# A change to a kernel

A Trainium2 kernel in Tile for eight cores. Each change is traced through the code before it is run; then its result is given, and at the end why.

## The inputs

From the reference program:

~~~python
D_MODEL = 1024
BATCH = 1
SEQ = 512
DEPTH = 1
NORM_EPS = 1e-6
CHUNK = 128
N_BRANCHES = 2
GMLP_WIDTH = D_MODEL
GMLP_GROUPS = 8
GMLP_GROUP_DIM = GMLP_WIDTH // GMLP_GROUPS
SSM_EXPAND = 2
D_INNER = SSM_EXPAND * D_MODEL
HEAD_DIM = 64
N_SSM_HEADS = D_INNER // HEAD_DIM
N_SSM_GROUPS = 8
HEADS_PER_GROUP = N_SSM_HEADS // N_SSM_GROUPS
D_STATE = 128
CONV_WIDTH = 4
CONV_DIM = D_INNER + 2 * N_SSM_GROUPS * D_STATE
SSM_NORM_GROUP = D_INNER // N_SSM_GROUPS
D_FF = 4 * D_MODEL
IN_PROJ_DIM = 2 * GMLP_WIDTH + D_INNER + CONV_DIM + N_SSM_HEADS + N_BRANCHES * D_MODEL
_SPLITS = tuple(np.cumsum([2 * GMLP_WIDTH, D_INNER, CONV_DIM, N_SSM_HEADS]).tolist())
kernel_name = "hybrid_gmlp_ssd_gated_block"
_first_inputs = setup_float32
_narrow_inputs = setup_float32
~~~

The reference program's inputs, by name, type and shape, before any split over the cores:

~~~text
x: bfloat16 [1, 512, 1024]
norm_mix_g: bfloat16 [1, 1024]
w_in: bfloat16 [1, 1024, 10272]
conv_w: bfloat16 [1, 4, 1, 4096]
conv_b: bfloat16 [1, 4096]
dt_bias: bfloat16 [1, 32]
a_log: bfloat16 [1, 32]
d_skip: bfloat16 [1, 32]
ssm_norm_g: bfloat16 [1, 2048]
v_norm_g: bfloat16 [1, 1024]
v_norm_b: bfloat16 [1, 1024]
w_spatial: bfloat16 [1, 8, 128, 128]
b_spatial: bfloat16 [1, 8, 128]
b_gates: bfloat16 [1, 2048]
w_proj_a: bfloat16 [1, 1024, 1024]
w_proj_b: bfloat16 [1, 2048, 1024]
w_out: bfloat16 [1, 1024, 1024]
norm_mlp_g: bfloat16 [1, 1024]
w_mlp_up: bfloat16 [1, 1024, 4096]
w_mlp_down: bfloat16 [1, 4096, 1024]
norm_final_g: bfloat16 [1024]
~~~

## The kernel

This version passes the check below.

~~~python
from concourse import bass, mybir
F32 = mybir.dt.float32
BF = mybir.dt.bfloat16
ACTF = mybir.ActivationFunctionType
OP = mybir.AluOpType
ALL = ("core_a", "core_b", "hbm")
EPS = 1e-6
NC4 = 4
def input_shard_spec():
    return {
        "dt_bias": (None, ALL),
        "a_log": (None, ALL),
        "d_skip": (None, ALL),
        "ssm_norm_g": (None, ALL),
        "v_norm_g": (None, ALL),
        "v_norm_b": (None, ALL),
        "w_spatial": (None, ALL, None, None),
        "b_spatial": (None, ALL, None),
        "w_proj_a": (None, None, ALL),
        "w_proj_b": (None, None, ALL),
        "w_out": (None, None, ALL),
        "w_mlp_up": (None, None, ALL),
        "w_mlp_down": (None, ALL, None),
    }
def kernel(tc, ins, outs):
    nc = tc.nc
    out = outs[0]
    pid = nc.partition_id()
    with (
        tc.sbuf_pool(name="sb", bufs=1) as sb,
        tc.sbuf_pool(name="wk", bufs=2) as wk,
        tc.psum_pool(name="ps", bufs=1) as ps,
        tc.manual_schedule(),
    ):
        def S(name, shape, dt=BF, tag=None):
            return sb.tile(shape, dt, name=name, tag=tag or name)
        def W(name, shape, dt=F32, bufs=None):
            return wk.tile(shape, dt, name=name, tag=name, bufs=bufs or 2)
        cnt = [0]
        def P(shape, dt=F32, tag="ps", bufs=6):
            cnt[0] += 1
            return ps.tile(shape, dt, name=f"ps{cnt[0]}", tag=tag, bufs=bufs)
        def Q(shape, dt=F32):
            return P(shape, dt, "q", 2)
        mm = nc.tensor.matmul
        V = nc.vector
        A = nc.scalar.activation
        G = nc.gpsimd
        C4 = range(4)
        xn = [S(f"xn{c}", [128, 1024]) for c in C4]
        xT = S("xT", [128, 8, 512])
        wz = S("wz", [128, 8, 256])
        wv = S("wv", [128, 8, 132])
        wc = S("wc", [128, 8, 512])
        wu = S("wu", [128, 8, 128])
        wg = S("wg", [128, 8, 256])
        xsl = S("xsl", [128, 4, 128])
        wpa = S("wpa", [128, 8, 128])
        wpb = S("wpb", [128, 16, 128])
        wo = S("wo", [128, 8, 128])
        wup = S("wup", [128, 8, 512])
        wdn = S("wdn", [128, 4, 1024])
        wsp = S("wsp", [128, 128])
        vra = S("vra", [20, 128])
        vrb = S("vrb", [15, 128])
        vr0 = S("vr0", [8, 128])
        small = S("small", [128, 8])
        vb_bc = S("vb_bc", [128, 128])
        bs_bc = S("bs_bc", [128, 128])
        gF = S("gF", [64, 256])
        vst = S("vst", [128, 8], F32)
        vall = S("vall", [128, 8, 8], F32)
        yaT = S("yaT", [128, 512])
        ya_all = S("ya_all", [128, 8, 512])
        ybT = [S(f"ybT{c}", [128, 2, 128]) for c in C4]
        yb_all = [S(f"yb_all{c}", [128, 8, 2, 128]) for c in C4]
        mT = [S(f"mT{c}", [128, 128]) for c in C4]
        m_all = [S(f"m_all{c}", [128, 8, 128]) for c in C4]
        x2T = [S(f"x2T{c}", [128, 128]) for c in C4]
        x2_all = [S(f"x2_all{c}", [128, 8, 128]) for c in C4]
        recv = [S(f"recv{c}", [128, 1024]) for c in range(3)]
        recv3 = [S(f"recv3{n}", [128, 768 - 512 * n]) for n in range(2)]
        fin = [S(f"fin{c}", [64, 256]) for c in C4]
        fin_all = [S(f"fin_all{c}", [64, 8, 256]) for c in C4]
        ident = S("ident", [128, 128])
        onesb = S("onesb", [128, 128])
        U = S("U", [128, 128])
        SU = S("SU", [128, 128])
        epst = S("epst", [128, 1], F32)
        nhalf = S("nhalf", [128, 4], F32)
        warm = S("warm", [128, 256])
        xc = S("xc", [128, 4, 516])
        aneg = S("aneg", [128, 4], F32)
        dume = S("dume", [128, 4], F32)
        x2d = ins["x"][0]
        win = ins["w_in"][0]
        cw = ins["conv_w"][0, :, 0, :]
        cb = ins["conv_b"][0]
        def wslice(off, n):
            return win[:, bass.ds(pid * n + off, n)].rearrange("(ko p) n -> p ko n", p=128)
        def rows(v):
            return v.rearrange("(a b) -> a b", b=128)
        def kpn(w):
            return w.rearrange("(k p) n -> p k n", p=128)
        L_ = nc.sync.dma_start
        M_ = nc.scalar.dma_start
        V.memset(warm[:], 1.0)
        V.memset(nhalf[:], -0.5)
        M_(out=xn[0][:], in_=x2d[0:128, :])
        M_(out=xn[1][:], in_=x2d[128:256, :])
        M_(out=vr0[:], in_=rows(ins["norm_mix_g"][0]))
        A(dume[:], nhalf[:], ACTF.Exp)
        wzs = wslice(2048, 256)
        for h in range(2):
            L_(out=wz[:, 4 * h:4 * h + 4, :], in_=wzs[:, 4 * h:4 * h + 4, :])
        for c in (2, 3):
            L_(out=xn[c][:], in_=x2d[c * 128:(c + 1) * 128, :])
        L_(out=wv[:, :, 0:128], in_=wslice(1024, 128))
        L_(out=wv[:, :, 128:132], in_=wslice(8192, 4))
        L_(out=small[:, 4:8], in_=ins["a_log"][0].partition_broadcast(128))
        L_(out=small[:, 0:4], in_=ins["dt_bias"][0].partition_broadcast(128))
        L_(out=wu[:], in_=wslice(0, 128))
        L_(out=wc[:, :, 256:384], in_=wslice(6144, 128))
        L_(out=wc[:, :, 384:512], in_=wslice(7168, 128))
        L_(out=wc[:, :, 0:256], in_=wslice(4096, 256))
        L_(out=wsp[:], in_=ins["w_spatial"][0, 0])
        L_(out=vb_bc[:], in_=ins["v_norm_b"][0].partition_broadcast(128))
        L_(out=bs_bc[:], in_=ins["b_spatial"][0, 0].partition_broadcast(128))
        L_(out=vrb[0:8, :], in_=rows(ins["norm_mlp_g"][0]))
        L_(out=vrb[8:10, :], in_=rows(ins["ssm_norm_g"][0]))
        L_(out=vrb[10:11, :], in_=ins["v_norm_g"][:, :])
        L_(out=vrb[11:13, :], in_=ins["b_gates"][0].rearrange("(t n) -> t n", t=2)[:, bass.ds(pid * 128, 128)])
        L_(
            out=vrb[13:15, :].rearrange("o (h p) -> o h p", p=64),
            in_=ins["d_skip"][0].rearrange("(q h) -> q h", h=2).unsqueeze(2).to_broadcast([2, 2, 64]),
        )
        L_(out=wg[:, :, 0:128], in_=wslice(8224, 128))
        L_(out=wg[:, :, 128:256], in_=wslice(9248, 128))
        G.memset(onesb[:], 1.0)
        G.affine_select(out=ident[:], in_=onesb[:], compare_op=OP.is_equal, fill=0.0, base=0, pattern=[[-1, 128]], channel_multiplier=1)
        G.dma_start(out=vra[0:4, :], in_=cw[:, bass.ds(pid * 256, 128)])
        G.dma_start(out=vra[4:8, :], in_=cw[:, bass.ds(pid * 256 + 128, 128)])
        G.dma_start(out=vra[8:12, :], in_=cw[:, bass.ds(pid * 128 + 2048, 128)])
        G.dma_start(out=vra[12:16, :], in_=cw[:, bass.ds(pid * 128 + 3072, 128)])
        G.dma_start(out=vra[16:18, :], in_=rows(cb[bass.ds(pid * 256, 256)]))
        G.dma_start(out=vra[18:20, :], in_=cb[2048:4096].rearrange("(t n) -> t n", t=2)[:, bass.ds(pid * 128, 128)])
        V.memset(epst[:], EPS)
        V.memset(xc[:, :, 0:3], 0.0)
        G.affine_select(out=U[:], in_=onesb[:], compare_op=OP.is_ge, fill=0.0, base=0, pattern=[[1, 128]], channel_multiplier=-1)
        G.affine_select(out=SU[:], in_=onesb[:], compare_op=OP.is_ge, fill=0.0, base=-1, pattern=[[-1, 128]], channel_multiplier=1)
        def rsqrt(dst, src, scale, n):
            V.tensor_scalar(dst, src, scale, EPS, OP.mult, OP.add)
            G.tensor_tensor(dst, dst, nhalf[0:dst.shape[0], 0:n], OP.pow)
        def bc3(ap, a, b):
            return ap.unsqueeze(2).to_broadcast([128, a, b])
        def rr(c):
            return slice(c * 128, (c + 1) * 128)
        with tc.collective(
            replica_groups=[list(range(8))],
            shared_outs=[vall[:], ya_all[:]] + [t[:] for t in yb_all + m_all + x2_all + recv + recv3 + fin_all],
            sems=24,
        ) as cc:
            sem = iter(cc.sems)
            def send(dst, src, **pat):
                s = next(sem)
                inc = cc.remote_dma_broadcast_einops(dst, src, remote_sem=s, **pat)
                cc.wait_inc(s, inc, acquire=[dst])
            wps_ = Q([128, 256])
            def warmup(n):
                for _ in range(n):
                    mm(wps_[:], warm[:, 0:128], warm[:], start=True, stop=True)
            warmup(11)
            sel = S("sel", [128, 4, 16, 4])
            s16 = S("s16", [128, 16], F32)
            s4 = S("s4", [64, 16], F32)
            pairm = S("pairm", [64, 64], F32)
            V.memset(sel[:], 0.0)
            V.tensor_reduce(s16[:], ident[:].rearrange("k (r a) -> k a r", a=16), axis=mybir.AxisListType.X, op=OP.add)
            V.tensor_reduce(s4[:], ident[0:64, 0:64].rearrange("k (a j) -> k a j", j=4), axis=mybir.AxisListType.X, op=OP.add)
            for j in C4:
                V.tensor_copy(sel[:, j, :, j], s16[:])
            V.tensor_copy(pairm[:].rearrange("k (a j) -> k a j", j=4), s4[:].unsqueeze(2).to_broadcast([64, 16, 4]))
            g0 = S("g0", [128, 8], F32)
            ss = S("ss", [128, 4], F32)
            rstd = S("rstd", [128, 4], F32)
            vg = S("vg", [128, 4, 128], F32)
            dtv = S("dtv", [128, 4, 4], F32)
            rhl = S("rhl", [128, 2, 4])
            def xpose(c):
                tp = [P([128, 4, 128], BF) for _ in range(2)] if c == 0 else [P([128, 8, 128], BF)] * 2
                for k in range(8):
                    nc.tensor.transpose(tp[k // 4][:, k % 4 if c == 0 else k, :], xn[c][:, k * 128:(k + 1) * 128], ident[:])
                tps_[c] = tp
            tps_ = {}
            def sq(c):
                jk = W("jk", [128, 1024], BF, 1)
                A(jk[:], xn[c][:], ACTF.Square, accum_out=ss[:, c:c + 1])
            def xevac(c):
                n = 4 if c == 0 else 8
                V.tensor_tensor(xT[:, 0:n, rr(c)], tps_[c][0][:, 0:n, :], bc3(g0[:, 0:n], n, 128), OP.mult)
            def rs(c):
                rsqrt(rstd[:, c:c + 1], ss[:, c:c + 1], 1.0 / 1024, 1)
            vps = []
            def vmm(c):
                if c % 2 == 0:
                    vps.append(Q([128, 2, 132]))
                p = vps[-1][:, c % 2, :]
                for k in range(8):
                    mm(p, xT[:, k, rr(c)], wv[:, k, :], start=(k == 0), stop=(k == 7))
            def dte(c):
                p = vps[c // 2][:, c % 2, :]
                V.scalar_tensor_tensor(dtv[:, c, :], p[:, 128:132], rstd[:, c:c + 1], small[:, 0:4], OP.mult, OP.add)
            zr = S("zr", [128, 3, 256])
            zps = {}
            def zmm(c, ks=range(8)):
                if c not in zps:
                    zps[c] = P([128, 256])
                p = zps[c]
                for k in ks:
                    mm(p[:], xT[:, k, rr(c)], wz[:, k, :], start=(k == 0), stop=(k == 7))
            def zev(c):
                A(zr[:, c, :], zps[c][:], ACTF.Copy, scale=rstd[:, c:c + 1])
            xpose(0)
            sq(0)
            warmup(1)
            vps0 = P([128, 8], BF)
            nc.tensor.transpose(vps0[:], vr0[:], ident[0:8, 0:8])
            V.tensor_copy(g0[:], vps0[:])
            xevac(0)
            for k in range(4, 8):
                A(xT[:, k, rr(0)], tps_[0][1][:, k - 4, :], ACTF.Copy, scale=g0[:, k:k + 1])
            sq(1)
            xpose(1)
            warmup(2)
            xevac(1)
            rs(0)
            zmm(0)
            rs(1)
            xpose(2)
            sq(2)
            xevac(2)
            zmm(1)
            xpose(3)
            rs(2)
            sq(3)
            xevac(3)
            zmm(2)
            for c in range(3):
                zev(c)
            rs(3)
            A(aneg[:], small[:, 4:8], ACTF.Exp)
            A(dume[:], nhalf[:], ACTF.Softplus)
            for c in C4:
                vmm(c)
            for c in C4:
                dte(c)
            V.tensor_copy(rhl[:, 0], rstd[:])
            V.tensor_tensor(rhl[:, 1], rstd[:], rhl[:, 0], OP.subtract)
            V.tensor_scalar(aneg[:], aneg[:], -1.0, None, OP.mult)
            dt = S("dt", [128, 16], F32)
            A(dt[:], dtv[:].rearrange("p c h -> p (c h)"), ACTF.Softplus)
            for c in C4:
                A(vg[:, c, :], vps[c // 2][:, c % 2, 0:128], ACTF.Gelu, scale=rstd[:, c:c + 1], accum_out=vst[:, c:c + 1])
            for c in C4:
                jv = W("jv", [128, 128], F32, 1)
                A(jv[:], vg[:, c, :], ACTF.Square, accum_out=vst[:, 4 + c:5 + c])
            A(wup[:, 0, 0:1], vst[:, 7:8], ACTF.Copy)
            xb = S("xb", [128, 4, 512])
            rbc = S("rbc", [128, 512], F32)
            uT = S("uT", [128, 512])
            tg = S("tg", [128, 2, 512])
            cdiag = S("cdiag", [128, 16, 128])
            def colmm(w, t, h=None):
                n = 512 if h is None else 256
                cols = slice(0, 512) if h is None else slice(256 * h, 256 * h + 256)
                p = P([128, n])
                for k in range(8):
                    mm(p[:], w[:, k, t * 128:(t + 1) * 128], xT[:, k, cols], start=(k == 0), stop=(k == 7))
                return p
            def xcevac(t, p):
                V.tensor_tensor(xc[:, t, 3:515], p[:], rbc[:], OP.mult)
            def conv(t):
                p2 = P([128, 512])
                for j in range(4):
                    mm(p2[:], cdiag[:, 4 * t + j, :], xc[:, t, j:j + 512], start=(j == 0), stop=(j == 3))
                return p2
            def silu(t, p2):
                A(xb[:, t, :], p2[:], ACTF.Silu, bias=veca[:, 16 + t:17 + t])
            pu_ = colmm(wu, 0)
            rps = P([128, 512])
            for c in C4:
                for i in range(2):
                    mm(rps[:, rr(c)], rhl[:, i, c:c + 1].to_broadcast([128, 128]), ident[:], start=(i == 0), stop=(i == 1))
            vpsa = P([128, 20], BF)
            nc.tensor.transpose(vpsa[:], vra[:], ident[0:20, 0:20])
            veca = S("veca", [128, 20], F32)
            V.tensor_copy(rbc[:], rps[:])
            V.tensor_copy(veca[:], vpsa[:])
            for i in (8, 9, 10, 11, 12, 13, 14, 15, 0, 1, 2, 3, 4, 5, 6, 7):
                G.tensor_scalar(cdiag[:, i, :], ident[:], veca[:, i:i + 1], None, OP.mult)
            da = S("da", [128, 16], F32)
            dhl = S("dhl", [128, 4, 2, 4])
            Ud = [S(f"Ud{c}", [128, 8, 128], tag=f"xn{c}") for c in C4]
            V.tensor_tensor(
                da[:].rearrange("p (c h) -> p c h", h=4), dt[:].rearrange("p (c h) -> p c h", h=4),
                aneg[:].unsqueeze(1).to_broadcast([128, 4, 4]), OP.mult,
            )
            da4 = da[:].rearrange("p (c h) -> p c h", h=4)
            V.tensor_copy(dhl[:, :, 0, :], da4)
            V.tensor_tensor(dhl[:, :, 1, :], da4, dhl[:, :, 0, :], OP.subtract)
            send(vall[:], vst[:], repeat="R p f -> S p R f")
            L_(out=wup[:], in_=kpn(ins["w_mlp_up"][0]))
            L_(out=wpa[:], in_=kpn(ins["w_proj_a"][0]))
            L_(out=wpb[:], in_=kpn(ins["w_proj_b"][0]))
            L_(out=xsl[:], in_=x2d[:, bass.ds(pid * 128, 128)].rearrange("(c p) n -> p c n", p=128))
            L_(out=wo[:], in_=kpn(ins["w_out"][0]))
            L_(out=wdn[:], in_=kpn(ins["w_mlp_down"][0]))
            for j in C4:
                L_(out=gF[j:64:4, :], in_=ins["norm_final_g"][256 * j:256 * j + 256].partition_broadcast(16))
            pB_ = colmm(wc, 2)
            Lm = S("Lm", [128, 4, 4, 128])
            ecs = S("ecs", [128, 16], F32)
            def udv(c):
                V.tensor_tensor(
                    Ud[c][:], U[:].unsqueeze(1).to_broadcast([128, 8, 128]),
                    bc3(dhl[:, c].rearrange("p i h -> p (i h)"), 8, 128), OP.mult,
                )
            def lmm(c):
                p = P([128, 512])
                for i in range(2):
                    mm(p[:], SU[:], Ud[c][:, 4 * i:4 * i + 4, :].rearrange("p h n -> p (h n)"), start=(i == 0), stop=(i == 1))
                A(Lm[:, c].rearrange("p h n -> p (h n)"), p[:], ACTF.Exp)
            udv(0)
            tmp = W("ugt", [128, 512], F32, 1)
            V.tensor_tensor(tmp[:], pu_[:], rbc[:], OP.mult)
            A(uT[:], tmp[:], ACTF.Gelu)
            cps = P([128, 32])
            mm(cps[:, 0:16], U[:], dhl[:, :, 0, :], start=True, stop=False)
            mm(cps[:, 0:16], U[:], dhl[:, :, 1, :], start=False, stop=True)
            mm(cps[:, 16:32], onesb[:], dhl[:, :, 0, :], start=True, stop=False)
            mm(cps[:, 16:32], onesb[:], dhl[:, :, 1, :], start=False, stop=True)
            pC_ = colmm(wc, 3)
            udv(1)
            xcevac(2, pB_)
            lmm(0)
            p0_ = colmm(wc, 0)
            cs = S("cs", [128, 32], F32)
            V.tensor_copy(cs[:], cps[:])
            pairs = [(0, 1), (1, 2), (2, 3), (0, 2), (1, 3), (0, 3)]
            dd = S("dd", [128, 6, 4], F32)
            for j, (a, b) in enumerate(pairs):
                prev = cs[:, 16 + 4 * a:20 + 4 * a]
                if b == a + 1:
                    V.tensor_tensor(dd[:, j, :], prev, cs[:, 4 * a:4 * a + 4], OP.subtract)
                else:
                    q = pairs.index((a, b - 1))
                    V.tensor_tensor(dd[:, j, :], dd[:, q, :], cs[:, 16 + 4 * (b - 1):20 + 4 * (b - 1)], OP.add)
            udv(2)
            lmm(1)
            xcevac(3, pC_)
            udv(3)
            lmm(2)
            c2 = conv(2)
            lmm(3)
            A(dd[:], dd[:], ACTF.Exp)
            A(ecs[:], cs[:, 0:16], ACTF.Exp)
            silu(2, c2)
            xcevac(0, p0_)
            vpsb = P([128, 16], BF)
            nc.tensor.transpose(vpsb[:, 0:15], vrb[:], ident[0:15, 0:15])
            vec = S("vec", [128, 16], F32)
            hbg = S("hbg", [128, 2], F32)
            ddiag = S("ddiag", [128, 2, 128])
            wps = P([128, 128], BF)
            nc.tensor.transpose(wps[:], wsp[:], ident[:])
            wT = S("wT", [128, 128])
            V.tensor_copy(vec[:, 0:15], vpsb[:, 0:15])
            V.tensor_tensor(wT[:], wps[:], U[:], OP.mult)
            vs = S("vs", [128, 8], F32)
            vv = S("vv", [128, 4], F32)
            vn = S("vn", [128, 4, 128])
            V.tensor_reduce(vs[:], vall[:].rearrange("p r f -> p f r"), axis=mybir.AxisListType.X, op=OP.add)
            V.tensor_scalar(vs[:], vs[:], 1.0 / 1024, None, OP.mult)
            V.tensor_tensor(vv[:], vs[:, 0:4], vs[:, 0:4], OP.mult)
            V.tensor_tensor(vv[:], vs[:, 4:8], vv[:], OP.subtract)
            V.tensor_scalar(vv[:], vv[:], 0.0, EPS, OP.max, OP.add)
            G.tensor_tensor(vv[:], vv[:], nhalf[:, 0:4], OP.pow)
            for c in (0, 1):
                G.tensor_scalar(vn[:, c, :], vg[:, c, :], vs[:, c:c + 1], vv[:, c:c + 1], OP.subtract, OP.mult)
            V.tensor_scalar(hbg[:], vec[:, 11:13], 0.5, None, OP.mult)
            for q in range(2):
                V.tensor_scalar(ddiag[:, q, :], ident[:], vec[:, 13 + q:14 + q], None, OP.mult)
            for j, (a, b) in enumerate(pairs):
                V.tensor_tensor(dd[:, j, :], dd[:, j, :], dt[:, 4 * a:4 * a + 4], OP.mult)
            p1_ = colmm(wc, 1)
            c3 = conv(3)
            silu(3, c3)
            xcevac(1, p1_)
            for c in (2, 3):
                V.tensor_scalar(vn[:, c, :], vg[:, c, :], vs[:, c:c + 1], vv[:, c:c + 1], OP.subtract, OP.mult)
            tps = P([128, 128])
            mm(tps[:], vb_bc[:], wT[:], start=True, stop=True)
            Tt = S("Tt", [128, 128], F32)
            V.tensor_tensor(Tt[:], tps[:], bs_bc[:], OP.add)
            def wups(*ks):
                for k in ks:
                    V.tensor_scalar(wup[:, k, :], wup[:, k, :], vec[:, k:k + 1], None, OP.mult)
            c0_ = conv(0)
            silu(0, c0_)
            xdt = [S(f"xdt{c}", [128, 4, 64]) for c in C4]
            pxs = [S(f"pxs{c}", [128, 384]) for c in C4]
            xdd = [S(f"xdd{j}", [128, 4, 64]) for j in range(6)]
            m_ = [S(f"m{c}", [128, 4, 128]) for c in C4]
            Hb = [None] + [S(f"Hb{c}", [128, 256]) for c in range(1, 4)]
            ssy = S("ssy", [128, 4], F32)
            rsy = S("rsy", [128, 4], F32)
            pcb = P([128, 4, 128])
            for c in C4:
                mm(pcb[:, c, :], xb[:, 2, rr(c)], xb[:, 3, rr(c)], start=True, stop=True)
            cbs = W("jk", [128, 1024], BF, 1)[:, 0:512].rearrange("p (c n) -> p c n", c=4)
            V.tensor_tensor(cbs, pcb[:], U[:].unsqueeze(1).to_broadcast([128, 4, 128]), OP.mult)
            def mv(c, e=V):
                e.tensor_tensor(m_[c][:], Lm[:, c], cbs[:, c, :].unsqueeze(1).to_broadcast([128, 4, 128]), OP.mult)
            mv(0)
            mv(1)
            mv(2, G)
            mv(3, G)
            sz = S("sz", [128, 4, 256])
            A(sz[:, 0, :], zr[:, 0, :], ACTF.Silu)
            c1_ = conv(1)
            silu(1, c1_)
            for c in (1, 2):
                A(sz[:, c, :], zr[:, c, :], ACTF.Silu)
            sps = P([128, 4, 128])
            for c in C4:
                mm(sps[:, c, :], vn[:, c, :], wT[:], start=True, stop=True)
            def zs(c):
                A(sz[:, c, :], zps[c][:], ACTF.Silu, scale=rstd[:, c:c + 1])
            pxp = {}
            def hd(ap):
                return ap.rearrange("p (h d) -> p h d", d=64)
            def px(c):
                p = P([128, 384], BF)
                for i, t in enumerate((2, 0, 1)):
                    nc.tensor.transpose(p[:, i * 128:(i + 1) * 128], xb[:, t, rr(c)], ident[:])
                A(pxs[c][:], p[:], ACTF.Copy)
                pxp[c] = hd(pxs[c][:, 128:384])
                for j, (a, b) in enumerate(pairs):
                    if a == c and j > 2:
                        G.tensor_tensor(xdd[j][:], pxp[c], bc3(dd[:, j, :], 4, 64), OP.mult)
            def xd(c, e=V):
                e.tensor_tensor(xdt[c][:], pxp[c], bc3(dt[:, 4 * c:4 * c + 4], 4, 64), OP.mult)
            def xdv(c):
                V.tensor_tensor(xdd[c][:], pxp[c], bc3(dd[:, c, :], 4, 64), OP.mult)
            def state(b):
                pst = P([128, 256])
                src = [(j, a) for j, (a, bb) in enumerate(pairs) if bb == b]
                for i, (j, a) in enumerate(src):
                    mm(pst[:], pxs[a][:, 0:128], xdd[j][:].rearrange("p h d -> p (h d)"), start=(i == 0), stop=(i == len(src) - 1))
                A(Hb[b][:], pst[:], ACTF.Copy)
            pys, y2s, yzs = {}, {}, {}
            def ydiag(c):
                py = Q([128, 256])
                pys[c] = py
                for q in range(2):
                    mm(py[:, q * 128:(q + 1) * 128], xb[:, q, rr(c)], ddiag[:, q, :], start=(q == 0), stop=False)
                for h in range(4):
                    mm(py[:, h * 64:(h + 1) * 64], m_[c][:, h, :], xdt[c][:, h, :], start=False, stop=(c == 0 and h == 3))
            pos = {}
            def yoffa(c):
                pos[c] = P([128, 256])
                mm(pos[c][:], xb[:, 3, rr(c)], Hb[c][:], start=True, stop=True)
            def y2(c):
                y2s[c] = W("y2", [128, 4, 64], BF)
                V.tensor_tensor(y2s[c][:], hd(pos[c][:]), bc3(ecs[:, 4 * c:4 * c + 4], 4, 64), OP.mult)
            def yoffb(c):
                mm(pys[c][:], ident[:], y2s[c][:].rearrange("p h d -> p (h d)"), start=False, stop=True)
            def yz(c):
                yzs[c] = W("yz", [128, 256], BF, 3)
                V.tensor_tensor(yzs[c][:], pys[c][:], sz[:, c, :], OP.mult)
            def jyq(c):
                jy = W("jy", [128, 256], BF, 1)
                A(jy[:], yzs[c][:], ACTF.Square, accum_out=ssy[:, c:c + 1])
            def rs_y(c):
                rsqrt(rsy[:, c:c + 1], ssy[:, c:c + 1], 1.0 / 256, 1)
            yns = {}
            def ynv(c):
                yns[c] = W("yn", [128, 256], BF)
                A(yns[c][:], yzs[c][:], ACTF.Copy, scale=rsy[:, c:c + 1])
            def yout(c):
                pt = P([128, 2, 128], BF)
                for q in range(2):
                    nc.tensor.transpose(pt[:, q, :], yns[c][:, q * 128:(q + 1) * 128], ident[:])
                V.tensor_tensor(ybT[c][:], pt[:], bc3(vec[:, 8:10], 2, 128), OP.mult)
                send(yb_all[c][:], ybT[c][:], repeat="R p q f -> S p R q f")
            def gate(t, h, p):
                hs = slice(256 * h, 256 * h + 256)
                gt = W("gt", [128, 256], F32)
                V.tensor_tensor(gt[:], p[:], rbc[:, hs], OP.mult)
                A(tg[:, t, hs], gt[:], ACTF.Tanh, scale=0.5, bias=hbg[:, t:t + 1])
            mA = S("mA", [128, 512], F32)
            def proja(h):
                pA = P([128, 256])
                for k in range(8):
                    mm(pA[:], wpa[:, k, :], ya_all[:, k, 256 * h:256 * h + 256], start=(k == 0), stop=(k == 7))
                return pA
            def mergea(h, pA):
                hs = slice(256 * h, 256 * h + 256)
                V.scalar_tensor_tensor(mA[:, hs], tg[:, 0, hs], 1.0, pA[:], OP.add, OP.mult)
            def projb(c):
                p = P([128, 128])
                for k in range(16):
                    mm(p[:], wpb[:, k, :], yb_all[c][:, k // 2, k % 2, :], start=(k == 0), stop=(k == 15))
                return p
            def merge(c, p):
                mB = W("mB", [128, 128], F32)
                V.scalar_tensor_tensor(mB[:], tg[:, 1, rr(c)], 1.0, p[:], OP.add, OP.mult)
                V.tensor_tensor(mT[c][:], mB[:], mA[:, rr(c)], OP.add)
                send(m_all[c][:], mT[c][:], repeat="R p f -> S p R f")
            def outp(c):
                p = P([128, 128])
                mm(p[:], xsl[:, c, :], ident[:], start=True, stop=False)
                for k in range(8):
                    mm(p[:], wo[:, k, :], m_all[c][:, k, :], start=False, stop=(k == 7))
                V.tensor_copy(x2T[c][:], p[:])
                send(x2_all[c][:], x2T[c][:], repeat="R p f -> S p R f")
            part = [S(f"part{c}", [128, 1024], tag=f"xn{c}") for c in C4]
            act = [S(f"act{c}", [128, 4, 128]) for c in C4]
            x2r, r2s = {}, {}
            def up(c, mid=None):
                for f in range(4):
                    if f == 2 and mid:
                        mid()
                    pu = P([128, 128])
                    for k in range(8):
                        mm(pu[:], wup[:, k, f * 128:(f + 1) * 128], x2_all[c][:, k, :], start=(k == 0), stop=(k == 7))
                    ru = W("ru", [128, 128], BF)
                    A(ru[:], pu[:], ACTF.Relu)
                    V.tensor_tensor(act[c][:, f, :], ru[:], ru[:], OP.mult)
                xr = W("xr", [128, 2, 16, 4], BF)
                for q in range(2):
                    V.tensor_copy(xr[:, q], x2_all[c][:].rearrange("p (j q) n -> p q n j", q=2)[:, q, bass.ds(pid * 16, 16), :])
                return xr
            def down(c):
                w = 256 if c == 3 else 512
                for n in range(1024 // w):
                    pd = P([128, w])
                    cols = slice(n * w, n * w + w)
                    for f in range(4):
                        mm(pd[:], act[c][:, f, :], wdn[:, f, cols], start=(f == 0), stop=(f == 3))
                    if n == (3 if c == 3 else 0):
                        V.tensor_copy(part[c][:, cols], pd[:])
                    else:
                        A(part[c][:, cols], pd[:], ACTF.Copy)
                    if c == 3 and n >= 2:
                        hs = slice(0, 768) if n == 2 else slice(768, 1024)
                        send(recv3[n - 2][:], part[c][:, hs], rearrange="R (S a) f -> S (R a) f")
                if c < 3:
                    send(recv[c][:], part[c][:], rearrange="R (S a) f -> S (R a) f")
            def resid(c, xr):
                pr = P([64, 256])
                for q in range(2):
                    mm(pr[:, q * 128:(q + 1) * 128], xr[:, q].rearrange("p a j -> p (a j)"), ident[:], start=(q == 0), stop=(q == 1))
                xx = S(f"x2r{c}", [64, 256])
                x2r[c] = xx
                jr = W("jr", [64, 256], BF, 1)
                s2 = W("s2", [64, 2], F32)
                V.tensor_copy(xx[:], pr[:])
                A(jr[:], xx[:], ACTF.Square, accum_out=s2[:, 0:1])
                return s2
            def resid2(c, s2):
                pq = P([64, 2])
                mm(pq[:, 0:1], pairm[:], s2[:, 0:1], start=True, stop=True)
                r2 = S(f"r2{c}", [64, 1], F32)
                r2s[c] = r2
                V.tensor_scalar(r2[:], pq[:, 0:1], 1.0 / 1024, EPS, OP.mult, OP.add)
                if c < 3:
                    V.reciprocal(r2[:], r2[:])
                    return
                V.tensor_scalar(em[c][:], r2[:], r2[:], EPS, OP.mult, OP.mult)
                dm = W("dm", [64, 64], F32, 1)
                V.tensor_scalar(dm[:], ident[0:64, 0:64], r2[:], None, OP.mult)
                V.tensor_copy(dms[c][:, 0, :], dm[:])
                V.tensor_tensor(dms[c][:, 1, :], dm[:], dms[c][:, 0, :], OP.subtract)
            em = {c: S(f"em{c}", [64, 1], F32) for c in (3,)}
            dms = {c: S(f"dms{c}", [64, 2, 64]) for c in (3,)}
            tfs = {}
            pfs = {}
            def finx(c):
                pfs[c] = P([64, 256])
                for i in range(2):
                    mm(pfs[c][:], dms[c][:, i, :], x2r[c][:], start=(i == 0), stop=False)
            def finp(c, js=C4):
                if c < 3:
                    pfs[c] = P([64, 256])
                pf = pfs[c]
                for j in js:
                    src = recv[c][:, j * 256:(j + 1) * 256] if c < 3 else recv3[j // 3][:, (j % 3) * 256:(j % 3) * 256 + 256]
                    mm(pf[:], sel[:, j].rearrange("k a i -> k (a i)"), src, start=(j == 0 and c < 3), stop=(j == 3))
            def fint(c):
                tf = pfs[c]
                if c < 3:
                    tf = W("tf", [64, 256], F32)
                    V.scalar_tensor_tensor(tf[:], pfs[c][:], r2s[c][:], x2r[c][:], OP.mult, OP.add)
                tfs[c] = tf
                jr = W("jr", [64, 256], BF, 1)
                s3 = W("s3", [64, 2], F32)
                A(jr[:], tf[:], ACTF.Square, accum_out=s3[:, 0:1])
                return s3
            def fina(c):
                finp(c)
                return fint(c)
            o2 = out[0] if len(out.shape) == 3 else out
            ov = o2.rearrange("(c r a) (j f) -> c (a j) r f", c=4, r=8, j=4)
            def finm(c, s3):
                pq2 = P([64, 2])
                mm(pq2[:, 0:1], pairm[:], s3[:, 0:1], start=True, stop=True)
                r3 = W("r3", [64, 1], F32)
                A(r3[:], pq2[:, 0:1], ACTF.Sqrt, scale=1.0 / 1024, bias=epst[0:64, :] if c < 3 else em[c][:])
                return r3
            def finv(c, r3):
                V.reciprocal(r3[:], r3[:])
                V.scalar_tensor_tensor(fin[c][:], tfs[c][:], r3[:], gF[:], OP.mult, OP.mult)
                for ph in [slice(0, 64)] if c < 3 else [slice(0, 32), slice(32, 64)]:
                    send(fin_all[c][ph], fin[c][ph, :], repeat="R p f -> S p R f")
            def finb(c, s3):
                finv(c, finm(c, s3))
            def store(c, q=nc.sync, ph=slice(0, 64)):
                q.dma_start(out=ov[c][ph], in_=fin_all[c][ph])
            st_ = S("st_", [128, 4, 128], F32)
            V.scalar_tensor_tensor(st_[:], sps[:], vec[:, 10:11], Tt[:].unsqueeze(1).to_broadcast([128, 4, 128]), OP.mult, OP.add)
            V.tensor_tensor(yaT[:], st_[:].rearrange("p c i -> p (c i)"), uT[:], OP.mult)
            send(ya_all[:], yaT[:], repeat="R p f -> S p R f")
            gp = {}
            def gmm(t, h, part):
                if part == 0:
                    gp[t, h] = P([128, 256])
                for k in range(4 * part, 4 * part + 4):
                    mm(gp[t, h][:], wg[:, k, t * 128:(t + 1) * 128], xT[:, k, 256 * h:256 * h + 256], start=(k == 0), stop=(k == 7))
            zmm(3, range(4))
            px(0)
            px(1)
            zmm(3, range(4, 8))
            px(2)
            px(3)
            zs(3)
            xd(0)
            xdv(0)
            xd(1)
            xdv(1)
            gmm(0, 0, 0)
            ydiag(0)
            state(1)
            ydiag(1)
            yz(0)
            jyq(0)
            xdv(2)
            xd(3, G)
            gmm(0, 0, 1)
            yoffa(1)
            state(2)
            state(3)
            gate(0, 0, gp[0, 0])
            rs_y(0)
            y2(1)
            xd(2)
            gmm(1, 0, 0)
            yoffb(1)
            yoffa(2)
            yoffa(3)
            ynv(0)
            yz(1)
            jyq(1)
            y2(2)
            gmm(1, 0, 1)
            rs_y(1)
            yout(0)
            y2(3)
            ydiag(2)
            ydiag(3)
            yoffb(2)
            yoffb(3)
            ynv(1)
            yz(2)
            jyq(2)
            yz(3)
            jyq(3)
            gate(1, 0, gp[1, 0])
            rs_y(2)
            rs_y(3)
            gmm(0, 1, 0)
            gmm(0, 1, 1)
            yout(1)
            ynv(2)
            ynv(3)
            gate(0, 1, gp[0, 1])
            gmm(1, 1, 0)
            gmm(1, 1, 1)
            yout(2)
            gate(1, 1, gp[1, 1])
            a0 = proja(0)
            yout(3)
            mergea(0, a0)
            b0 = projb(0)
            merge(0, b0)
            wups(0, 1)
            b1 = projb(1)
            merge(1, b1)
            a1 = proja(1)
            mergea(1, a1)
            V.tensor_scalar(wo[:], wo[:], 0.5, None, OP.mult)
            wups(2, 3)
            b2 = projb(2)
            merge(2, b2)
            outp(0)
            wups(4, 5, 6, 7)
            b3 = projb(3)
            merge(3, b3)
            outp(1)
            A(dume[:], nhalf[:], ACTF.Sqrt, bias=epst[:], scale=-1.0)
            outp(2)
            x0 = up(0)
            x1 = up(1)
            outp(3)
            s0 = resid(0, x0)
            down(0)
            resid2(0, s0)
            s1 = resid(1, x1)
            x2_ = up(2)
            resid2(1, s1)
            down(1)
            t0 = fina(0)
            s2_ = resid(2, x2_)
            x3 = up(3, lambda: finb(0, t0))
            t1 = fina(1)
            store(0)
            resid2(2, s2_)
            s3_ = resid(3, x3)
            down(2)
            q1 = finm(1, t1)
            finv(1, q1)
            resid2(3, s3_)
            store(1)
            down(3)
            finp(2)
            t2 = fint(2)
            finx(3)
            wps2 = Q([128, 256])
            for _ in range(2):
                mm(wps2[:], warm[:, 0:128], warm[:], start=True, stop=True)
            finp(3, (0, 1, 2))
            q2 = finm(2, t2)
            finp(3, (3,))
            finv(2, q2)
            t3 = fint(3)
            finb(3, t3)
            store(2)
            store(3, nc.scalar, slice(0, 32))
            store(3, nc.sync, slice(32, 64))
~~~

## The check

Each version is built for the chip and then run in the instruction-level simulator with its race detector on. The run must end, and the outputs must be finite and agree with the reference within bounds. A version can fail by a data race, a semaphore race, a deadlock, NaN or inf, wrong values, a read of memory that it has not written, or a refusal by the build. The simulator fills memory that was never written with NaN and refuses most reads of bytes that still belong to an earlier tile. Tile gives a tile its slot at its first write; tiles of one tag take their slots in the order in which the code first writes them, while other ready work may be reordered; a deadlock over slots is found when the kernel is built.

## Change 1, to the kernel above

~~~diff
--- before.py
+++ after.py
@@ -606,6 +606,9 @@
                 jr = W("jr", [64, 256], BF, 1)
                 s3 = W("s3", [64, 2], F32)
                 A(jr[:], tf[:], ACTF.Square, accum_out=s3[:, 0:1])
+                if c > 1:
+                    tfs[c] = st_[0:64, 2 * c - 4:2 * c - 2, :].rearrange("p a n -> p (a n)")
+                    V.tensor_tensor(tfs[c], tf[:], gF[:], OP.mult)
                 return s3
             def fina(c):
                 finp(c)
@@ -615,12 +618,17 @@
             def finm(c, s3):
                 pq2 = P([64, 2])
                 mm(pq2[:, 0:1], pairm[:], s3[:, 0:1], start=True, stop=True)
+                return finr(c, pq2)
+            def finr(c, pq2):
                 r3 = W("r3", [64, 1], F32)
                 A(r3[:], pq2[:, 0:1], ACTF.Sqrt, scale=1.0 / 1024, bias=epst[0:64, :] if c < 3 else em[c][:])
                 return r3
             def finv(c, r3):
                 V.reciprocal(r3[:], r3[:])
-                V.scalar_tensor_tensor(fin[c][:], tfs[c][:], r3[:], gF[:], OP.mult, OP.mult)
+                if c > 1:
+                    V.tensor_scalar(fin[c][:], tfs[c], r3[:], None, OP.mult)
+                else:
+                    V.scalar_tensor_tensor(fin[c][:], tfs[c][:], r3[:], gF[:], OP.mult, OP.mult)
                 for ph in [slice(0, 64)] if c < 3 else [slice(0, 32), slice(32, 64)]:
                     send(fin_all[c][ph], fin[c][ph, :], repeat="R p f -> S p R f")
             def finb(c, s3):
~~~

### Trace

1. The hunks in order.
   - Hunk 1 (`fint`): for c = 2 and 3, `tfs[c]` becomes a [64, 256] F32 view of `st_`. A new VectorE `tensor_tensor` writes `tf * gF` into it.
   - Hunk 2a (`finm`): the Sqrt part moves into `finr(c, pq2)`. The tags "ps" and "r3" and the operands stay.
   - Hunk 2b (`finv`): for c > 1, `V.tensor_scalar(fin[c][:], tfs[c], r3[:], None, OP.mult)` replaces the three-operand form. Chunks 0 and 1 keep it.
   - No pool tile, semaphore or send is added.

2. Names. `fint` reads `st_`, which is assigned by `st_ = S("st_", [128, 4, 128], F32)` below the definition of `fint`. It is a closure variable, and the first call to `fint` is `t0 = fina(0)`, well after that assignment. `finr` is likewise defined before `finm` is first called. `finm` returns the r3 from `finr`, so `q1`, `q2` and `finb` still receive a tile.

3. Shapes of the view. For c = 2 the slice is `2 * c - 4:2 * c - 2` = 0:2, so `st_[0:64, 0:2, :]` becomes [64, 256]. For c = 3 it is 2:4, also [64, 256], and it ends at the fourth block, inside the tile. Blocks are 128 elements and adjacent, so merging a and n gives one contiguous run of 256. The two ranges are disjoint, so chunk 3 cannot overwrite the product that `finv(2)` reads.

4. Is anything in `st_` still wanted? Its earlier accesses are the `V.scalar_tensor_tensor(st_[:], sps[:], ...)` write and the `V.tensor_tensor(yaT[:], st_[:]..., uT[:], OP.mult)` read. No later line uses the old contents. Both are VectorE accesses that come before the new writes, and Tile tracks the write after read on the tile. Tag "st_" has one tile and no other claimant, so no other tile takes those bytes.

5. Types of `tfs[c]`. For c = 0 and 1 it stays a tile, and `finv` uses `tfs[c][:]`. For c = 2 and 3 it is already an access pattern, and the new branch uses `tfs[c]` bare. In `fint`, `tf` is kept as a local name, so the Square and the multiply read the original tile, not the new view. `s3` is therefore the sum of squares of the unscaled row, as it must be.

6. Operands of the new multiply. For c = 2, `tf` is an SBUF F32 tile, `gF` is BF16 in SBUF, and both start at partition 0, so the rule on start quadrants is met. For c = 3, `tf` is `pfs[3]`, [64, 256] F32 in PSUM, with `gF` in SBUF. The Trainium skill's PSUM page allows VectorE one tensor input from PSUM, and this has exactly one. The output is F32 in SBUF. `gF` is filled by the four `L_(out=gF[j:64:4, :], ...)` loads, which together cover partitions 0 to 63.

7. Does chunk 3 create a bank conflict? `A(jr[:], tf[:], ACTF.Square, ...)` and `V.tensor_tensor(tfs[c], tf[:], gF[:], OP.mult)` both read the bank of `pfs[3]`. Before, VectorE's read came in `finv`, behind the chain Square, `pq2`, Sqrt, reciprocal. That chain no longer separates them. The PSUM page says that even a read against a read on one bank and quadrant collides. However, both accesses go to one tile, and Tile serializes any two engines on the same bank within a tensor, reads included. VectorE therefore waits for the Square, and the only cost is time. The bank is also free of TensorE by then: `finp(3, (3,))` carries `stop=(j == 3)` and both readers depend on it.

8. Slots and order. "tf" has two slots and is first written for c = 0, 1, 2. The third waits for slot 0, whose last reader is `finv(0)` inside `up(3)`, earlier in the code. `tf(2)` is now released at the new multiply, which is sooner. `pfs[3]` is also released sooner. VectorE order at the end is multiply(2), `finv(2)`, multiply(3), `finv(3)`. Multiply(3) needs `finp(3, (3,))`, which is TensorE work that waits on nothing from a later VectorE instruction. No cycle appears.

9. `finv` for c > 1. `tfs[c]` is F32 SBUF, `r3` is an F32 [64, 1] scalar, and the output is BF16 `fin[c]`. The form matches `V.tensor_scalar(dm[:], ident[0:64, 0:64], r2[:], None, OP.mult)`.

10. Values. The old result is (tf · r3) · gF; the new one is (tf · gF) · r3 with an F32 intermediate. Only the last bits of rounding can differ. `em[3]` enters the Sqrt bias as before, so chunk 3's scaling is consistent.

11. Weighing. No fault was found. The riskiest new access is VectorE's read of `pfs[3]` beside ScalarE's Square, closed by both lines using `tf[:]` of one tile, which Tile orders by bank. The forecast is a pass.

Verdict before the run: it passes the check (chance of passing: 95 in 100).

### Result

The version passed the check.

## Why change 1 passed

A near version deadlocked:

~~~text
concourse.bass_interp.DeadlockException: Deadlock detected!
Tile ugt_1445 (needed by I-1446, InstTensorTensor from kernel.py::611) is waiting for a slot of tag 'ugt' (without tag= or offset=, a tile's tag is its name) of pool 'wk' (bufs=1); all of that tag's slots are held by ugt_1428.
If the tiles on a line above must be live at the same time, raise bufs= for their tag or give some of them another tag.
Core 0, ins I-1449, InstReciprocal from kernel.py::627 deadlocked waiting for instruction I-1446, InstTensorTensor from kernel.py::611 to start in instruction I-1449
[cut]
~~~

From that version to this one:

~~~diff
--- before.py
+++ after.py
@@ -608,5 +608,5 @@
                 A(jr[:], tf[:], ACTF.Square, accum_out=s3[:, 0:1])
                 if c > 1:
-                    tfs[c] = W("ugt", [128, 512], F32, 1)[0:64, 256 * c - 512:256 * c - 256]
+                    tfs[c] = st_[0:64, 2 * c - 4:2 * c - 2, :].rearrange("p a n -> p (a n)")
                     V.tensor_tensor(tfs[c], tf[:], gF[:], OP.mult)
                 return s3
@@ -757,9 +757,9 @@
             for _ in range(2):
                 mm(wps2[:], warm[:, 0:128], warm[:], start=True, stop=True)
-            finp(3)
-            pq2_ = P([64, 2])
-            mm(pq2_[:, 0:1], pairm[:], t2[:, 0:1], start=True, stop=True)
+            finp(3, (0, 1, 2))
+            q2 = finm(2, t2)
+            finp(3, (3,))
+            finv(2, q2)
             t3 = fint(3)
-            finv(2, finr(2, pq2_))
             finb(3, t3)
             store(2)
~~~

The easiest place to break is the lifetime of the chunk 2 product: `fint(2)` writes `tfs[2]` and only `finv(2, q2)` reads it, with chunk 3 writing a product of its own.

The near version took each product from `W("ugt", [128, 512], F32, 1)`, a one-slot tag, and called `fint(3)` before `finv(2, finr(2, pq2_))`. The message names the result: `ugt_1445`, needed by I-1446 (InstTensorTensor), waits for the slot held by `ugt_1428`; I-1449 (InstReciprocal) waits for I-1446 to start. Line 611 is the multiply in `fint` and line 627 the reciprocal in `finv`; only at `fint(3)`, with `finv(2)` behind it, is an earlier product still unread, so the tiles are the chunk 3 and chunk 2 products. The chunk 2 tile is freed only after the multiply that follows that reciprocal in `finv(2)`, and that stands behind the chunk 3 write in VectorE's order. The cycle closes. The deciding rule is in the message: with `bufs=1` a second live tile of the tag gets no slot.

Here `st_` is one tile already written, so the views `0:2` and `2:4` ask for no slot and do not overlap. Its last earlier reader is the `yaT` product. `finv(2, q2)` also now precedes `t3 = fint(3)`, which would free a one-slot tile in time. Each edit alone should break this cycle; neither was run alone.

The near failure came at build, so no program reached a chip.

The trace in hindsight. The forecast was right. Steps 3, 4 and 8 decided it: the ranges 0:2 and 2:4 of `st_` are disjoint, its old contents have no reader after `yaT`, and the VectorE order is multiply 2, `finv(2)`, multiply 3, `finv(3)`. The answer to the doubt in step 7 over ScalarE and VectorE reading `pfs[3]` rests on Tile's same-bank ordering. No step rested on left-out lines.

To carry over. When a result is moved into a reused buffer between two pipelined chunks, check whether the next chunk's first write asks for a new slot of a one-slot tag before the earlier chunk's last read on the same engine, or only takes a disjoint view of a tile already live.
